# Output projection with the whole of w_out resident and the merged activations streamed per query block through DRAM

A Trainium2 kernel in Tile, reviewed for correctness before it was run.

## The reference

~~~python
import math
import jax, jax.numpy as jnp
from jax import lax
import numpy as np
D_MODEL = 1024
BATCH = 1
SEQ = 1024
DEPTH = 1
N_META = 16
CONV_WIDTH = 3
D_CONV = D_MODEL
CONV_GROUPS = 16
SB_HEAD_DIM = 64
SB_HEADS = 16
D_ATTN = SB_HEADS * SB_HEAD_DIM
N_BRANCH = 2
D_IN = 3 * D_CONV + 3 * D_ATTN + N_BRANCH * D_MODEL
D_FF = 2816
Q_BLOCK = 128
RMS_EPS = 1e-6
kernel_name = "hybrid_shortconv_stickbreaking_convffn_block"
def rms_norm(x, g):
    xf = x.astype(jnp.float32)
    y = xf * lax.rsqrt(jnp.mean(xf * xf, axis=-1, keepdims=True) + RMS_EPS)
    return (y * g.astype(jnp.float32)).astype(x.dtype)
def causal_dwconv(x, w):
    k, c = w.shape
    return lax.conv_general_dilated(
        x, w.reshape(k, 1, c).astype(x.dtype),
        window_strides=(1,), padding=[(k - 1, 0)],
        dimension_numbers=("NWC", "WIO", "NWC"),
        feature_group_count=c)
def stick_breaking_attention(q, k, v):
    seq_len = q.shape[1]
    scale = 1.0 / math.sqrt(q.shape[-1])
    bounds = [(0, N_META)] + [(s, min(s + Q_BLOCK, seq_len))
                              for s in range(N_META, seq_len, Q_BLOCK)]
    outs = []
    for q0, q1 in bounds:
        qb = q[:, q0:q1]
        kb = k[:, :q1]
        vb = v[:, :q1].astype(jnp.float32)
        z = jnp.einsum("bqhd,bkhd->bhqk", qb, kb,
                       preferred_element_type=jnp.float32) * scale
        t_idx = jnp.arange(q0, q1)[:, None]
        s_idx = jnp.arange(q1)[None, :]
        causal = s_idx < t_idx
        log_beta = jax.nn.log_sigmoid(z)
        log_fail = jnp.where(causal, log_beta - z, 0.0)
        survive = lax.cumsum(log_fail, axis=3, reverse=True) - log_fail
        a = jnp.where(causal, jnp.exp(log_beta + survive), 0.0)
        o = jnp.einsum("bhqk,bkhd->bqhd", a, vb)
        outs.append(o.astype(v.dtype))
    return jnp.concatenate(outs, axis=1)
def hybrid_mixer(xn, w_in, conv_w_mix, w_proj_conv, w_proj_attn, b_gate, w_out):
    bsz, seq_len, _ = xn.shape
    h = xn @ w_in
    splits = np.cumsum([D_CONV, D_CONV, D_CONV, D_ATTN, D_ATTN, D_ATTN, D_MODEL])
    b_c, c_c, h_c, q, k, v, g_conv, g_attn = jnp.split(h, list(splits), axis=-1)
    y_conv = b_c * causal_dwconv(c_c * h_c, conv_w_mix)
    branch_conv = y_conv @ w_proj_conv
    hd = (bsz, seq_len, SB_HEADS, SB_HEAD_DIM)
    o = stick_breaking_attention(q.reshape(hd), k.reshape(hd), v.reshape(hd))
    branch_attn = o.reshape(bsz, seq_len, D_ATTN) @ w_proj_attn
    gate_conv = jax.nn.sigmoid(g_conv + b_gate[0])
    gate_attn = jax.nn.sigmoid(g_attn + b_gate[1])
    merged = gate_conv * branch_conv + gate_attn * branch_attn
    return merged @ w_out
def conv_gated_mlp(xn, w_up_gate, conv_w_ffn, w_down):
    u, g = jnp.split(xn @ w_up_gate, 2, axis=-1)
    u = causal_dwconv(u, conv_w_ffn)
    return (jax.nn.gelu(u) * g) @ w_down
def setup_inputs(seed: int = 0) -> dict:
    key = jax.random.key(seed)
    ks = jax.random.split(key, 16)
    f32 = jnp.float32
    def normal(k, shape, scale):
        return jax.random.normal(k, shape, f32) * scale
    def gain(k):
        return 1.0 + normal(k, (DEPTH, D_MODEL), 0.05)
    return {
        "x": normal(ks[0], (BATCH, SEQ, D_MODEL), 1.0),
        "meta_tokens": normal(ks[1], (N_META, D_MODEL), 1.0),
        "g_pre_mix": gain(ks[2]),
        "w_in": normal(ks[3], (DEPTH, D_MODEL, D_IN), D_MODEL ** -0.5),
        "conv_w_mix": normal(ks[4], (DEPTH, CONV_WIDTH, D_CONV), CONV_WIDTH ** -0.5),
        "w_proj_conv": normal(ks[5], (DEPTH, D_CONV, D_MODEL), D_CONV ** -0.5),
        "w_proj_attn": normal(ks[6], (DEPTH, D_ATTN, D_MODEL), D_ATTN ** -0.5),
        "b_gate": normal(ks[7], (DEPTH, N_BRANCH, D_MODEL), 0.02),
        "w_out": normal(ks[8], (DEPTH, D_MODEL, D_MODEL), D_MODEL ** -0.5),
        "g_post_mix": gain(ks[9]),
        "g_pre_ffn": gain(ks[10]),
        "w_up_gate": normal(ks[11], (DEPTH, D_MODEL, 2 * D_FF), D_MODEL ** -0.5),
        "conv_w_ffn": normal(ks[12], (DEPTH, CONV_WIDTH, D_FF), CONV_WIDTH ** -0.5),
        "w_down": normal(ks[13], (DEPTH, D_FF, D_MODEL), D_FF ** -0.5),
        "g_post_ffn": gain(ks[14]),
    }
def reference(x, meta_tokens, g_pre_mix, w_in, conv_w_mix, w_proj_conv, w_proj_attn,
              b_gate, w_out, g_post_mix, g_pre_ffn, w_up_gate, conv_w_ffn, w_down,
              g_post_ffn):
    bsz = x.shape[0]
    meta = jnp.broadcast_to(meta_tokens[None].astype(x.dtype), (bsz, N_META, D_MODEL))
    h = jnp.concatenate([meta, x], axis=1)
    for layer in range(DEPTH):
        mix = hybrid_mixer(rms_norm(h, g_pre_mix[layer]), w_in[layer], conv_w_mix[layer],
                           w_proj_conv[layer], w_proj_attn[layer], b_gate[layer],
                           w_out[layer])
        h = h + rms_norm(mix, g_post_mix[layer])
        ffn = conv_gated_mlp(rms_norm(h, g_pre_ffn[layer]), w_up_gate[layer],
                             conv_w_ffn[layer], w_down[layer])
        h = h + rms_norm(ffn, g_post_ffn[layer])
    return h[:, N_META:, :]
_drawn_inputs = setup_inputs
def setup_inputs(seed=0):
    import zlib
    import numpy as np
    out = dict(_drawn_inputs(seed))
    spreads = {}
    factors = {'b_gate': 8.0}
    for name, (base, spread) in spreads.items():
        noise = np.random.default_rng([zlib.crc32(name.encode()), seed]).standard_normal(out[name].shape)
        drawn = base * np.exp(spread * noise) if base else spread * noise
        out[name] = __import__('jax').numpy.asarray(drawn.astype(out[name].dtype))
    for name, factor in factors.items():
        out[name] = (out[name] * factor).astype(out[name].dtype)
    return out
~~~

## The kernel before

This version passed the check below.

~~~python
from contextlib import ExitStack
import concourse.bass as bass
import concourse.tile as tile
from concourse import mybir
from concourse.masks import make_identity
from concourse._compat import with_exitstack
F32 = mybir.dt.float32
F32R = mybir.dt.float32r
AF = mybir.ActivationFunctionType
ALU = mybir.AluOpType
PSUM = bass.MemoryType.PSUM
P = 128
D = 1024
KB = D // P
NMETA = 16
T0 = 14
NT = 1040
NQ = NT - T0
CH = NQ // 3
QB = CH // 3
NPAIR = 8
DFF = 2816
NFF = DFF // P
EPS = 1e-6
@with_exitstack
def block_kernel(ctx, tc, x, meta_tokens, g_pre_mix, w_in, channels, w_proj_conv,
                 w_proj_attn, w_out, g_post_mix, g_pre_ffn, w_up_gate, w_down,
                 g_post_ffn, out):
    nc = tc.nc
    def pool(name, bufs=1, side="left", space=None):
        kw = dict(name=name, bufs=bufs, reuse_waits="tile")
        if space is not None:
            kw["space"] = space
        else:
            kw["side"] = side
        return tc.tile_pool(**kw)
    const = ctx.enter_context(pool("const"))
    wpool = ctx.enter_context(pool("weights", 2, "right"))
    ident = const.tile([P, P], F32, name="ident")
    make_identity(nc, ident)
    par = const.tile([P, 106], F32, name="par")
    ones_up = const.tile([QB, QB], F32, name="ones_up")
    nc.gpsimd.memset(ones_up, 0.0)
    nc.gpsimd.affine_select(out=ones_up, in_=ones_up, pattern=[[-1, QB]], compare_op=ALU.is_gt,
                            fill=1.0, base=0, channel_multiplier=1)
    o_d = tc.dram_tile([D, NQ], F32, name="o_d")
    y_d = tc.dram_tile([D, NQ], F32, name="y_d")
    gc_d = tc.dram_tile([D, NQ], F32, name="gc_d")
    ga_d = tc.dram_tile([D, NQ], F32, name="ga_d")
    m_d = tc.dram_tile([D, NQ], F32, name="m_d")
    h_d = tc.dram_tile([NQ, D], F32, name="h_d")
    def split(hi, lo, src, lo_engine=None):
        nc.scalar.copy(hi, src)
        (lo_engine or nc.vector).tensor_tensor(lo, src, hi.bitcast(F32), op=ALU.subtract)
    def rstd_of(small, ssq, n):
        v = small.tile([P, 1], F32, name="v", tag="v")
        s = small.tile([P, 1], F32, name="s", tag="s")
        t = small.tile([P, 1], F32, name="t", tag="t")
        v, s, t, ssq = v[:n], s[:n], t[:n], ssq[:n]
        nc.vector.tensor_scalar(v, ssq, 1.0 / D, EPS, op0=ALU.mult, op1=ALU.add)
        nc.scalar.activation(s, v, AF.Sqrt)
        nc.vector.reciprocal(s, s)
        nc.vector.scalar_tensor_tensor(t, s, v, s, op0=ALU.mult, op1=ALU.mult)
        nc.vector.tensor_scalar(t, t, -0.5, 1.5, op0=ALU.mult, op1=ALU.add)
        nc.vector.tensor_tensor(s, s, t, op=ALU.mult)
        return s
    class Dense:
        def __init__(self, pspool, items):
            self.ps = pspool
            self.items = items
            self.raw, self.hl = {}, {}
            self.i, self.gen, self.total, self.later = 0, None, 0, []
        def defer(self, n, fn):
            self.later.append((self.total + n, fn))
        def flush(self, limit=None):
            while self.later and (limit is None or self.later[0][0] <= limit):
                self.later.pop(0)[1]()
        def load(self, i):
            if i < len(self.items) and i not in self.raw and i not in self.hl:
                w = self.items[i][0]
                raw = wpool.tile([P, D], F32, name="raw", tag="raw")
                nc.sync.dma_start(raw, w)
                self.raw[i] = raw
        def prep(self, i):
            if i < len(self.items) and i not in self.hl:
                self.load(i)
                raw = self.raw.pop(i)
                hi = wpool.tile([P, D], F32R, name="whi", tag="whi")
                lo = wpool.tile([P, D], F32R, name="wlo", tag="wlo")
                split(hi, lo, raw, nc.gpsimd)
                self.hl[i] = (hi, lo)
        def run(self, i):
            self.prep(i)
            self.prep(i + 1)
            self.load(i + 2)
            w, src, chunks, evac = self.items[i]
            hi, lo = self.hl[i]
            for ci, (a, n) in enumerate(chunks):
                ps = self.ps.tile([P, 512], F32, name="mm", tag="mm")[:, :n]
                for kb in range(KB):
                    wh = hi[:, kb * P:(kb + 1) * P]
                    wl = lo[:, kb * P:(kb + 1) * P]
                    xh, xl = src(kb, a, n)
                    nc.tensor.matmul(ps, wh, xh, start=(kb == 0), stop=False)
                    nc.tensor.matmul(ps, wh, xl, start=False, stop=False)
                    nc.tensor.matmul(ps, wl, xh, start=False, stop=(kb == KB - 1))
                    if kb < KB - 1:
                        yield
                evac(ci, a, n, ps)
                yield
            del self.hl[i]
        def chunk(self):
            return [self.step() for _ in range(8)][-1]
        def step(self):
            while self.i < len(self.items):
                if self.gen is None:
                    self.gen = self.run(self.i)
                try:
                    next(self.gen)
                    self.total += 1
                    self.flush(self.total)
                    return True
                except StopIteration:
                    self.gen = None
                    self.i += 1
            return False
        def until(self, i):
            while self.i < i and self.step():
                pass
            self.flush()
    def col_block(w, c):
        return w[c]
    psA = ctx.enter_context(ExitStack())
    ps_mm = psA.enter_context(pool("ps_mm", 3, space=PSUM))
    ps_z = psA.enter_context(pool("ps_z", 2, space=PSUM))
    ps_tp = psA.enter_context(pool("ps_tp", 2, space=PSUM))
    ps_av = psA.enter_context(pool("ps_av", 1, space=PSUM))
    xnt_ctx = ctx.enter_context(ExitStack())
    xnt_pool = xnt_ctx.enter_context(pool("xnt"))
    xnT = xnt_pool.tile([P, 2, KB, NT], F32R, name="xnT")
    def to_features(dst_hi, dst_lo, src, n, pp):
        for j in range(2):
            tp = pp.tile([P, 512], F32, name="tp", tag="tp")
            for k in range(4):
                kb = 4 * j + k
                nc.tensor.transpose(tp[:, k * P:k * P + n], src[:n, kb * P:(kb + 1) * P],
                                    ident[:n, :n])
            tv = tp.rearrange("p (k n) -> p k n", k=4)[:, :, :n]
            split(dst_hi[:, 4 * j:4 * j + 4], dst_lo[:, 4 * j:4 * j + 4], tv)
    at_ctx = ctx.enter_context(ExitStack())
    heads = at_ctx.enter_context(pool("heads", 3, "right"))
    work = at_ctx.enter_context(pool("work", 2, "right"))
    def w_mix(k, b):
        return par[:, k * 8 + b:k * 8 + b + 1]
    def bias_gate(k, b):
        return par[:, 24 + k * 8 + b:24 + k * 8 + b + 1]
    def w_ffn(k, b):
        return par[:, 40 + k * NFF + b:40 + k * NFF + b + 1]
    def conv3(dst, src, n, wt):
        nc.scalar.activation(dst, src[:, 2:2 + n], AF.Copy, scale=wt(2))
        nc.vector.scalar_tensor_tensor(dst, src[:, 1:1 + n], wt(1), dst, op0=ALU.mult, op1=ALU.add)
        nc.vector.scalar_tensor_tensor(dst, src[:, 0:n], wt(0), dst, op0=ALU.mult, op1=ALU.add)
    def src_x(kb, a, n):
        return xnT[:, 0, kb, a:a + n], xnT[:, 1, kb, a:a + n]
    CH_Q = [(T0, CH), (T0 + CH, CH), (T0 + 2 * CH, CH)]
    CH_C = [(T0 - 2, CH + 2), (T0 + CH, CH), (T0 + 2 * CH, CH)]
    CH_K = [(0, T0 + CH), (T0 + CH, CH), (T0 + 2 * CH, CH)]
    QH, QL, KK, V = {}, {}, {}, {}
    def item_q(p):
        def evac(ci, a, n, ps):
            if ci == 0:
                QH[p] = [heads.tile([P, NQ], F32R, name="qh", tag="qh") for _ in range(2)]
                QL[p] = [heads.tile([P, NQ], F32R, name="ql", tag="ql") for _ in range(2)]
                for h in range(2):
                    z0 = 64 * (1 - h)
                    nc.gpsimd.memset(QL[p][h][z0:z0 + 64, :].bitcast(F32), 0.0)
            c = slice(a - T0, a - T0 + n)
            for h in range(2):
                own, other = slice(64 * h, 64 * h + 64), slice(64 - 64 * h, 128 - 64 * h)
                hi, lo = QH[p][h], QL[p][h]
                nc.scalar.copy(hi[own, c], ps[own])
                nc.vector.tensor_copy(hi[other, c], ps[own])
                nc.vector.tensor_tensor(lo[own, c], ps[own], hi[own, c].bitcast(F32), op=ALU.subtract)
        return (col_block(w_in, 24 + p), src_x, CH_Q, evac)
    def item_k(p):
        def evac(ci, a, n, ps):
            if ci == 0:
                KK[p] = [heads.tile([P, NT], F32R, name="kk", tag="kk") for _ in range(2)]
            c = slice(a, a + n)
            for h in range(2):
                own, other = slice(64 * h, 64 * h + 64), slice(64 - 64 * h, 128 - 64 * h)
                k = KK[p][h]
                nc.scalar.copy(k[own, c], ps[own])
                nc.vector.tensor_tensor(k[other, c], ps[own], k[own, c].bitcast(F32), op=ALU.subtract)
        return (col_block(w_in, 32 + p), src_x, CH_K, evac)
    def item_v(p):
        st = {}
        def evac(ci, a, n, ps):
            if ci == 0:
                st["vt"] = work.tile([P, NT], F32, name="vt", tag="wk", bufs=4)
            vt = st["vt"]
            nc.scalar.copy(vt[:, a:a + n], ps)
            if ci < 2:
                return
            vv = heads.tile([P, 9, 2, P], F32R, name="vv", tag="vv", bufs=2)
            V[p] = vv
            def tokens(k0, kn, m):
                tp = ps_tp.tile([P, 512], F32, name="tp", tag="tp")
                for k in range(kn):
                    s0 = (k0 + k) * P
                    nc.tensor.transpose(tp[:m, k * P:(k + 1) * P], vt[:, s0:s0 + m], ident)
                tv = tp[:m, :kn * P].rearrange("p (k h d) -> p k h d", k=kn, h=2)
                split(vv[:m, k0:k0 + kn, :, 0:64], vv[:m, k0:k0 + kn, :, 64:128], tv)
            dense.defer(1, lambda: tokens(0, 4, P))
            dense.defer(2, lambda: tokens(4, 4, P))
            dense.defer(3, lambda: tokens(8, 1, 16))
        return (col_block(w_in, 40 + p), src_x, CH_K, evac)
    def items_conv(cb):
        st = {}
        def evac_c(ci, a, n, ps):
            if ci == 0:
                st["c"] = work.tile([P, NT], F32, name="cc", tag="wk", bufs=4)
            nc.scalar.copy(st["c"][:, a - 12:a - 12 + n], ps)
        def evac_h(ci, a, n, ps):
            c = st["c"][:, a - 12:a - 12 + n]
            nc.vector.tensor_tensor(c, c, ps, op=ALU.mult)
            if ci == 2:
                st["y"] = work.tile([P, NT], F32, name="yy", tag="wk", bufs=4)
                conv3(st["y"][:, :NQ], st["c"], NQ, lambda k: w_mix(k, cb))
        def evac_b(ci, a, n, ps):
            y = st["y"][:, a - T0:a - T0 + n]
            nc.vector.tensor_tensor(y, y, ps, op=ALU.mult)
            if ci == 2:
                nc.sync.dma_start(y_d[cb * P:(cb + 1) * P, :], st["y"][:, :NQ])
        return [(col_block(w_in, 8 + cb), src_x, CH_C, evac_c),
                (col_block(w_in, 16 + cb), src_x, CH_C, evac_h),
                (col_block(w_in, cb), src_x, CH_Q, evac_b)]
    def item_gate(which, ob):
        st = {}
        def evac(ci, a, n, ps):
            if ci == 0:
                st["g"] = gate_pool().tile([P, NT], F32, name="gt", tag="wk", bufs=gp["n"])
            g = st["g"]
            nc.scalar.activation(g[:, a - T0:a - T0 + n], ps, AF.Sigmoid, bias=bias_gate(which, ob))
            if ci == 2:
                nc.sync.dma_start((gc_d, ga_d)[which][ob * P:(ob + 1) * P, :], g[:, :NQ])
        return (col_block(w_in, 48 + 8 * which + ob), src_x, CH_Q, evac)
    gp = {"p": work, "n": 4}
    def gate_pool():
        return gp["p"]
    COST1, COST2 = (726.0, 1752.0, 2778.0), (1000.0, 1900.0, 2800.0)
    def stage1(p, h, g):
        res = []
        qh, ql, kk = QH[p][h], QL[p][h], KK[p][h]
        nk_end = P + QB * (3 * g + 2)
        for b in range(3 * g, 3 * g + 3):
            nk = P + QB * b
            q0 = QB * b
            fl = work.tile([P, NT], F32, name="fl", tag="fl")[:QB]
            be = work.tile([P, NT], F32, name="be", tag="be", bufs=6)[:QB]
            nch = -(-nk // 512)
            wch = 2 * (-(-nk // (2 * nch)))
            c0 = 0
            while c0 < nk:
                n = min(wch, nk - c0)
                z = ps_z.tile([P, 512], F32, name="z", tag="z")[:QB, :n]
                nc.tensor.matmul(z, qh[:, q0:q0 + QB], kk[:, c0:c0 + n], start=True, stop=False)
                nc.tensor.matmul(z, ql[:, q0:q0 + QB], kk[:, c0:c0 + n], start=False, stop=True)
                nc.scalar.activation(fl[:, c0:c0 + n], z, AF.Sigmoid, scale=-0.125)
                nc.scalar.activation(be[:, c0:c0 + n], z, AF.Sigmoid, scale=0.125)
                c0 += n
                if late:
                    late.pop(0)()
                if c0 < nk:
                    yield n
            def weights(fl=fl, be=be, nk=nk):
                nc.vector.tensor_tensor(fl[:, nk - QB:nk], fl[:, nk - QB:nk], ones_up, op=ALU.max)
                nc.vector.tensor_tensor_scan(fl[:, :nk][:, ::-1], fl[:, :nk][:, ::-1],
                                             fl[:, :nk][:, ::-1], 1.0, op0=ALU.mult, op1=ALU.min)
                nc.gpsimd.tensor_tensor(be[:, 0:nk - 1], be[:, 0:nk - 1], fl[:, 1:nk], op=ALU.mult)
                nc.gpsimd.affine_select(out=be[:, nk - QB:nk], in_=be[:, nk - QB:nk],
                                        pattern=[[-1, QB]], compare_op=ALU.is_gt, fill=0.0,
                                        base=0, channel_multiplier=1)
                pad = min(P * (-(-nk // P)), nk_end)
                if pad > nk:
                    nc.gpsimd.memset(be[:, nk:pad], 0.0)
            late.append(weights)
            res.append((be, nk))
            if len(res) == 3:
                units[(p, h, g)] = res
            yield n
    def stage2(p, h, g):
        blocks = units.pop((p, h, g))
        vv = V[p]
        nk_end = blocks[-1][1]
        nkb = -(-nk_end // P)
        av = ps_av.tile([P, 512], F32, name="av", tag="av")[:, :CH]
        pend = []
        def products(kb, n, off, ah, al):
            w = vv[:n, kb, h, :]
            nc.tensor.matmul(av[:, off:], w, ah[:n, off:], start=(kb == 0), stop=False)
            nc.tensor.matmul(av[:, off:], w, al[:n, off:], start=False, stop=(kb == nkb - 1))
        unit = COST2[g] / (nkb + 3)
        for kb in range(nkb):
            n = min(P, nk_end - kb * P)
            js = [j for j in range(3) if blocks[j][1] > kb * P]
            off = QB * js[0]
            tp = ps_tp.tile([P, 512], F32, name="tp", tag="tp")
            for j in js:
                nc.tensor.transpose(tp[:n, QB * j:QB * (j + 1)], blocks[j][0][:, kb * P:kb * P + n],
                                    ident[:QB, :QB])
            ah = work.tile([P, CH], F32R, name="ah", tag="ah", bufs=4)
            al = work.tile([P, CH], F32R, name="al", tag="al", bufs=4)
            split(ah[:n, off:], al[:n, off:], tp[:n, off:CH])
            pend.append((kb, n, off, ah, al))
            if len(pend) > 2:
                products(*pend.pop(0))
            yield unit
        while pend:
            products(*pend.pop(0))
            yield unit
        if (h, g) == (0, 0):
            OT[p] = work.tile([P, NT], F32, name="ot", tag="wk", bufs=4)
        ot = OT[p]
        tmp = work.tile([P, CH], F32, name="otmp", tag="otmp")
        a, b = (0, 64) if h == 0 else (64, 0)
        nc.scalar.copy(tmp[a:a + 64], av[b:b + 64])
        nc.vector.tensor_tensor(ot[a:a + 64, CH * g:CH * (g + 1)], av[a:a + 64], tmp[a:a + 64],
                                op=ALU.add)
        if (h, g) == (1, 2):
            nc.sync.dma_start(o_d[p * P:(p + 1) * P, :], ot[:, :NQ])
        yield unit
    units, OT, late = {}, {}, []
    gate_items = [item_gate(1, ob) for ob in range(8)] + [item_gate(0, ob) for ob in range(8)]
    n_gate = [1, 1, 1, 1, 1, 1, 1, 4]
    items, marks = [], []
    items += [item_v(0), item_q(0), item_k(0)]
    gi = 0
    for p in range(NPAIR):
        items += items_conv(p)
        for _ in range(n_gate[p]):
            items.append(gate_items[gi])
            gi += 1
        if p + 1 < NPAIR:
            items += [item_v(p + 1), item_q(p + 1), item_k(p + 1)]
        marks.append(len(items))
    items += gate_items[gi:]
    n_gates = len(items)
    dense = Dense(ps_mm, items)
    def start_items(x_block):
        gens = [dense.run(0), dense.run(1)]
        def chunk(i, n):
            for _ in range(n):
                next(gens[i], None)
        for c in range(3):
            for b in range(3):
                x_block(3 * c + b)
                if c > 0 and b < 2:
                    chunk(b, 8)
        chunk(0, 9)
        chunk(1, 9)
    with ExitStack() as p0:
        small = p0.enter_context(pool("p0s", 4, "right"))
        gb = work.tile([P, NT], F32, name="gb", tag="wk", bufs=4)[:, :D]
        junk = work.tile([P, NT], F32, name="junk", tag="wk", bufs=4)[:, :D]
        warm = small.tile([P, 1], F32, name="warm", bufs=1)
        nc.vector.memset(warm, 1.0)
        nc.scalar.activation(warm, warm, AF.Sqrt)
        xts = {}
        def x_load(b):
            n = P if b < 8 else 16
            xt = work.tile([P, NT], F32, name="xt", tag="be", bufs=6)[:, :D]
            if b == 0:
                nc.sync.dma_start(xt[:NMETA, :], meta_tokens)
                nc.sync.dma_start(xt[NMETA:, :], x[:P - NMETA, :])
            elif b < 9:
                nc.sync.dma_start(xt[:n, :], x[P * b - NMETA:P * b - NMETA + n, :])
            xts[b] = xt
        def x_block(b):
            if b + 3 < 9:
                x_load(b + 3)
            n = P if b < 8 else 16
            xt = xts[b]
            xn = work.tile([P, NT], F32, name="xn", tag="fl")[:, :D]
            ssq = small.tile([P, 1], F32, name="ssq", tag="ssq")
            nc.scalar.activation((xn if b < 2 else junk)[:n], xt[:n], AF.Square, accum_out=ssq[:n])
            r = rstd_of(small, ssq, n)
            if b < 3:
                nc.vector.scalar_tensor_tensor(xn[:n], xt[:n], r, gb[:n], op0=ALU.mult, op1=ALU.mult)
            else:
                nc.gpsimd.tensor_tensor(xn[:n], xt[:n], gb[:n], op=ALU.mult)
                nc.vector.tensor_scalar(xn[:n], xn[:n], r, None, op0=ALU.mult)
            to_features(xnT[:, 0, :, b * P:b * P + n], xnT[:, 1, :, b * P:b * P + n], xn, n, ps_tp)
        x_load(0)
        nc.sync.dma_start(gb, g_pre_mix.partition_broadcast(P))
        x_load(1)
        x_load(2)
        dense.load(0)
        dense.load(1)
        nc.sync.dma_start(par, channels)
        start_items(x_block)
    dense.i, dense.total = 2, 48
    dense.until(3)
    LAG = 2500.0
    units_in_order = [(p, h, g) for p in range(NPAIR) for h in range(2) for g in range(3)]
    cost1, cost2 = COST1, COST2
    total1, total2 = 16 * sum(cost1), 16 * sum(cost2)
    pair1 = 2 * sum(cost1)
    def stream1():
        for u in units_in_order:
            for c in stage1(*u):
                yield c, u
    def stream2():
        for u in units_in_order:
            for c in stage2(*u):
                yield c, u
    s1, s2 = stream1(), stream2()
    done1, done2, n1, n2 = 0.0, 0.0, 0, 0
    ends1, t = [], 0.0
    for u in units_in_order:
        t += cost1[u[2]]
        ends1.append(t)
    ends2, t = [], 0.0
    for u in units_in_order:
        t += cost2[u[2]]
        ends2.append(t)
    cur, credit = 0, 0.0
    ratio = 1.0 + total2 / total1
    while True:
        pick2 = done2 / total2 <= done1 / total1
        if n2 < len(ends1) and done1 < min(ends1[n2] + LAG, total1):
            pick2 = False
        if n1 >= len(ends1) or n1 >= n2 + 2:
            pick2 = True
        got = next(s2 if pick2 else s1, None)
        if got is None:
            break
        cost = got[0]
        if cur < NPAIR:
            left = max((pair1 * (cur + 1) - done1) * ratio, cost)
            credit += cost * (24 * marks[cur] - dense.total) / left
            while credit >= 1.0 and dense.i < marks[cur]:
                dense.step()
                credit -= 1.0
        else:
            dense.step()
        if pick2:
            done2 += cost
            while n2 < len(ends2) and done2 >= ends2[n2] - 0.5:
                n2 += 1
        else:
            done1 += cost
            while n1 < len(ends1) and done1 >= ends1[n1] - 0.5:
                n1 += 1
            if n1 >= len(ends1):
                late.pop(0)()
            if cur < NPAIR and done1 >= pair1 * (cur + 1) - 0.5:
                dense.until(marks[cur])
                cur, credit = cur + 1, 0.0
    at_ctx.close()
    slots_r = ctx.enter_context(ExitStack())
    slotA = ctx.enter_context(pool("slotA", 1, "right"))
    slots_bc = ctx.enter_context(ExitStack())
    slotB = slots_bc.enter_context(pool("slotB", 1, "right"))
    slotC = slots_bc.enter_context(pool("slotC", 1, "right"))
    s_ctx = ctx.enter_context(ExitStack())
    sw = s_ctx.enter_context(pool("sw", 2, "right"))
    gp["p"], gp["n"] = sw, 2
    def slot_tile(pl, name):
        return pl.tile([P, 2, KB, CH], F32R, name=name, tag="t")
    def load_split(tiles, src_d, kb):
        raw = sw.tile([P, NT], F32, name="ld", tag="ld")
        nc.sync.dma_start(raw[:, :NQ], src_d[kb * P:(kb + 1) * P, :])
        for c in range(3):
            split(tiles[c][:, 0, kb, :], tiles[c][:, 1, kb, :], raw[:, c * CH:(c + 1) * CH])
    yT = [slot_tile(pl, "yT") for pl in (slotA, slotB, slotC)]
    k = 0
    for _ in range(3 * (n_gates - dense.i)):
        if k < 8:
            load_split(yT, y_d, k)
            k += 1
        dense.chunk()
    while k < 8:
        load_split(yT, y_d, k)
        k += 1
    xnt_ctx.close()
    slots_de = ctx.enter_context(ExitStack())
    slotD = slots_de.enter_context(pool("slotD"))
    slotE = slots_de.enter_context(pool("slotE"))
    slots_f = ctx.enter_context(ExitStack())
    slotF = slots_f.enter_context(pool("slotF"))
    wq_ctx = ctx.enter_context(ExitStack())
    oT = [slot_tile(pl, "oT") for pl in (slotD, slotE, slotF)]
    CH3 = [(0, CH), (CH, CH), (2 * CH, CH)]
    def src_of(tiles):
        def src(kb, a, n):
            c = a // CH
            t, o = tiles[c], a - c * CH
            return t[:, 0, kb, o:o + n], t[:, 1, kb, o:o + n]
        return src
    def item_pc(ob):
        st = {}
        def evac(ci, a, n, ps):
            if ci == 0:
                st["g"] = sw.tile([P, NT], F32, name="gcl", tag="wk")
                nc.sync.dma_start(st["g"][:, :NQ], gc_d[ob * P:(ob + 1) * P, :])
            g = st["g"]
            nc.vector.tensor_tensor(g[:, a:a + n], g[:, a:a + n], ps, op=ALU.mult)
            if ci == 2:
                nc.sync.dma_start(m_d[ob * P:(ob + 1) * P, :], g[:, :NQ])
        return (col_block(w_proj_conv, ob), src_of(yT), CH3, evac)
    mT = []
    def item_pa(ob):
        st = {}
        def evac(ci, a, n, ps):
            if ci == 0:
                if ob == 0:
                    mT.extend(slot_tile(pl, "mT") for pl in (slotA, slotB, slotC))
                st["g"] = sw.tile([P, NT], F32, name="gal", tag="wk")
                st["m"] = sw.tile([P, NT], F32, name="ml", tag="ld")
                nc.sync.dma_start(st["g"][:, :NQ], ga_d[ob * P:(ob + 1) * P, :])
                nc.sync.dma_start(st["m"][:, :NQ], m_d[ob * P:(ob + 1) * P, :])
            g, m = st["g"][:, a:a + n], st["m"][:, a:a + n]
            nc.vector.tensor_tensor(g, g, ps, op=ALU.mult)
            nc.gpsimd.tensor_tensor(g, g, m, op=ALU.add)
            split(mT[ci][:, 0, ob, :], mT[ci][:, 1, ob, :], g)
        return (col_block(w_proj_attn, ob), src_of(oT), CH3, evac)
    items += [item_pc(ob) for ob in range(8)] + [item_pa(ob) for ob in range(8)]
    xn2 = []
    CHU = [(0, CH), (CH, CH), (2 * CH, CH)]
    CHG = [(2, CH - 2), (CH, CH), (2 * CH, CH)]
    k = 0
    for _ in range(24):
        dense.chunk()
        if k < 8:
            load_split(oT, o_d, k)
            k += 1
    wq = wq_ctx.enter_context(pool("wq", 2))
    def load_wq(qt):
        hi = wq.tile([P, KB, 256], F32R, name="wqh", tag="wqh")
        lo = wq.tile([P, KB, 256], F32R, name="wql", tag="wql")
        for hf in range(2):
            raw = wpool.tile([P, D], F32, name="raw", tag="raw")
            rv = raw.rearrange("p (k n) -> p k n", k=KB)
            nc.sync.dma_start(raw, w_out[2 * qt + hf])
            split(hi[:, :, hf * P:(hf + 1) * P], lo[:, :, hf * P:(hf + 1) * P], rv, nc.gpsimd)
        return hi, lo
    wqs = []
    for i in range(24):
        dense.chunk()
        if i == 21:
            wqs.append(load_wq(0))
    s_ctx.close()
    psA.close()
    psB = ctx.enter_context(ExitStack())
    ps_mm2 = psB.enter_context(pool("ps_mm2", 3, space=PSUM))
    ps_tp2 = psB.enter_context(pool("ps_tp2", 2, space=PSUM))
    ps_o = psB.enter_context(pool("ps_o", 3, space=PSUM))
    o_ctx = ctx.enter_context(ExitStack())
    ow = o_ctx.enter_context(pool("ow", 1, "right"))
    osml = o_ctx.enter_context(pool("osml", 4, "right"))
    g_post = ow.tile([P, D], F32, name="g_post")
    g_pre2 = ow.tile([P, D], F32, name="g_pre2")
    nc.sync.dma_start(g_post, g_post_mix.partition_broadcast(P))
    nc.sync.dma_start(g_pre2, g_pre_ffn.partition_broadcast(P))
    xn2 = [slot_tile(slotD, "xn2"), slot_tile(slotE, "xn2")]
    wk = slotF.tile([P, 2, KB, CH], F32, name="owork", tag="t").rearrange("p a k n -> p (a k n)")
    ring = [wk[:, i * D:(i + 1) * D] for i in range(5)]
    ring.append(ow.tile([P, D], F32, name="ring5"))
    ff_items, act, conv_in = [], {}, {}
    dense3 = Dense(ps_mm2, ff_items)
    def out_block(b, qt, hi, lo, ssq):
        ps = ps_o.tile([P, 512], F32, name="po", tag="po")[:QB, :256]
        c, o = b // 3, (b % 3) * QB
        for kb in range(KB):
            mh = mT[c][:, 0, kb, o:o + QB]
            ml = mT[c][:, 1, kb, o:o + QB]
            nc.tensor.matmul(ps, mh, hi[:, kb, :], start=(kb == 0), stop=False)
            nc.tensor.matmul(ps, ml, hi[:, kb, :], start=False, stop=False)
            nc.tensor.matmul(ps, mh, lo[:, kb, :], start=False, stop=(kb == KB - 1))
        cs = slice(qt * 256, (qt + 1) * 256)
        dst = ring[b % 6][:QB, cs]
        sq = ow.tile([P, 256], F32, name="sq", tag="sq")
        nc.scalar.activation(sq[:QB], ps, AF.Square, accum_out=ssq[:QB, qt:qt + 1])
        nc.vector.tensor_tensor(dst, ps, g_post[:QB, cs], op=ALU.mult)
    def post_block(b, ssq):
        t = b * QB
        h = ring[b % 6][:QB]
        xv = ow.tile([P, D], F32, name="xv", tag="xv", bufs=2)[:QB]
        if b == 0:
            nc.sync.dma_start(xv[0:2], meta_tokens[T0:NMETA, :])
            nc.sync.dma_start(xv[2:], x[0:QB - 2, :])
        else:
            nc.sync.dma_start(xv, x[t - 2:t - 2 + QB, :])
        s0 = osml.tile([P, 1], F32, name="s0", tag="s0")
        nc.vector.reduce_sum(s0[:QB], ssq[:QB], axis=mybir.AxisListType.X)
        r = rstd_of(osml, s0, QB)
        nc.vector.scalar_tensor_tensor(h, h, r, xv, op0=ALU.mult, op1=ALU.add)
        nc.sync.dma_start(h_d[t:t + QB, :], h)
        s2 = osml.tile([P, 1], F32, name="s2", tag="s2")
        nc.scalar.activation(xv, h, AF.Square, accum_out=s2[:QB])
        r2 = rstd_of(osml, s2, QB)
        nc.vector.scalar_tensor_tensor(h, h, r2, g_pre2[:QB], op0=ALU.mult, op1=ALU.mult)
        def transposed():
            c, o = b // 3, (b % 3) * QB
            if b == 6:
                xn2.append(slot_tile(slotA, "xn2"))
            to_features(xn2[c][:, 0, :, o:o + QB], xn2[c][:, 1, :, o:o + QB], h, QB, ps_tp2)
        to_transpose.append(transposed)
    ffn = {}
    def item_u(fb):
        def evac(ci, a, n, ps):
            if ci == 0:
                conv_in[fb] = (wk[:, 3072 + fb * NQ:3072 + (fb + 1) * NQ] if fb < 2 else
                               ffn["u"].tile([P, NQ], F32, name="u", tag="u"))
            u = conv_in[fb]
            nc.scalar.copy(u[:, a:a + n], ps)
            if ci == 2:
                cv = ffn["u"].tile([P, D], F32, name="cv", tag="cv")
                conv3(cv, u, D, lambda k: w_ffn(k, fb))
                nc.scalar.activation(cv, cv, AF.Gelu_apprx_tanh)
                conv_in[fb] = cv
        return (col_block(w_up_gate, fb), src_of(xn2), CHU, evac)
    def item_g(fb):
        def evac(ci, a, n, ps):
            if ci == 0:
                act[fb] = (ffn["p"].tile([P, D], F32R, name="ahi", tag="ahi", bufs=4),
                           ffn["p"].tile([P, D], F32R, name="alo", tag="alo", bufs=4))
            ah, al = act[fb]
            c = slice(a - 2, a - 2 + n)
            cv = conv_in[fb][:, c]
            nc.vector.tensor_tensor(cv, cv, ps, op=ALU.mult)
            split(ah[:, c], al[:, c], cv)
        return (col_block(w_up_gate, NFF + fb), src_of(xn2), CHG, evac)
    NG = NFF // 2
    for gi in range(NG):
        ff_items += [item_u(2 * gi), item_u(2 * gi + 1), item_g(2 * gi), item_g(2 * gi + 1)]
    to_transpose = []
    DEFER = 3
    sums = {}
    for qi in range(8):
        qt = qi % 4
        hi, lo = wqs.pop(0)
        if qi < 7:
            wqs.append(load_wq((qi + 1) % 4))
        blocks = range(6) if qi < 4 else range(6, 9)
        for b in blocks:
            if qt == 0:
                sums[b] = osml.tile([P, 4], F32, name="sums", tag="sums", bufs=9)
            out_block(b, qt, hi, lo, sums[b])
            if qi == 6 and b == 6:
                dense3.load(0)
            if qi == 7 and b == 6:
                dense3.prep(0)
                dense3.load(1)
            if to_transpose and len(to_transpose) >= (DEFER if qt == 3 else 1):
                to_transpose.pop(0)()
            if qt == 3:
                post_block(b, sums[b])
    first = [dense3.run(0), dense3.run(1)]
    for g in (first[0], first[0], first[1], first[1]):
        for _ in range(8):
            next(g)
        if to_transpose:
            to_transpose.pop(0)()
    o_ctx.close()
    wq_ctx.close()
    slots_f.close()
    slots_bc.close()
    fu = ctx.enter_context(pool("fu", 2, "right"))
    fp = ctx.enter_context(pool("ffn", 2))
    fsml = ctx.enter_context(pool("fsml", 4))
    ffn["p"], ffn["u"] = fp, fu
    accs = [fp.tile([P, D], F32, name=f"acc{i}", bufs=1) for i in range(8)]
    def down_weights(fb, pl, tag, engine):
        raw = wpool.tile([P, D], F32, name="raw", tag="raw")
        nc.sync.dma_start(raw, w_down[fb * P:(fb + 1) * P, :])
        hi = pl.tile([P, D], F32R, name=tag + "hi", tag=tag + "hi")
        lo = pl.tile([P, D], F32R, name=tag + "lo", tag=tag + "lo")
        split(hi, lo, raw, engine)
        return hi, lo
    ssqs = {}
    def down(gi, wd):
        last = gi == NG - 2
        nj = len(wd)
        for tb in range(8):
            if last:
                ssqs[tb] = fsml.tile([P, 2], F32, name="fs", tag="fs")
            for hf in range(2):
                if last and hf:
                    ps = ps_mm2.tile([P, 512], F32, name="mm", tag="mm")
                else:
                    ps = ps_o.tile([P, 512], F32, name="po", tag="po")
                c = slice(hf * 512, (hf + 1) * 512)
                for j in range(nj):
                    ah, al = act[2 * gi + j]
                    hi, lo = wd[j]
                    th, tl = ah[:, tb * P:(tb + 1) * P], al[:, tb * P:(tb + 1) * P]
                    nc.tensor.matmul(ps, th, hi[:, c], start=(j == 0), stop=False)
                    nc.tensor.matmul(ps, tl, hi[:, c], start=False, stop=False)
                    nc.tensor.matmul(ps, th, lo[:, c], start=False, stop=(j == nj - 1))
                a = accs[tb][:, c]
                if gi == 0:
                    nc.vector.tensor_copy(a, ps)
                else:
                    nc.vector.tensor_tensor(a, a, ps, op=ALU.add)
                if last:
                    sq = fu.tile([P, NQ], F32, name="sq", tag="u")[:, :512]
                    nc.scalar.activation(sq, a, AF.Square, accum_out=ssqs[tb][:, hf:hf + 1])
                    eng = nc.vector if (tb == 7 and hf) else nc.gpsimd
                    eng.tensor_tensor(a, a, g_post2[:, c], op=ALU.mult)
            yield tb
    def ffn_steps(gi):
        if gi == 0:
            for g in first:
                for _ in range(9):
                    next(g, None)
                yield
            dense3.i = 2
        for _ in range(6 if gi == 0 else 12):
            dense3.chunk()
            yield
    pend, wd = None, []
    for gi in range(NG):
        for s, _ in enumerate(ffn_steps(gi)):
            if s == 3:
                g0 = gi if gi < NG - 2 else NG - 2
                if gi != NG - 2:
                    wd = [down_weights(2 * g0 + j, fp, "d", nc.gpsimd) for j in range(2)]
            if gi == NG - 1 and s == 9:
                wd.append(down_weights(2 * gi, wpool, "w", nc.vector))
            if pend is not None and s >= 1:
                next(pend, None)
        pend = down(gi, wd) if gi < NG - 2 else None
    wd.append(down_weights(2 * NG - 1, wpool, "w", nc.vector))
    pend = down(NG - 2, wd)
    g_post2 = fu.tile([P, NQ], F32, name="g_post2", tag="u")[:, :D]
    nc.sync.dma_start(g_post2, g_post_ffn.partition_broadcast(P))
    hbs = []
    def load_h(tb):
        if tb < 8:
            pl, tag = ((wpool, "raw"), (fu, "cv"))[tb % 2]
            hb = pl.tile([P, D], F32, name="hb", tag=tag)
            nc.sync.dma_start(hb, h_d[2 + tb * P:2 + (tb + 1) * P, :])
            hbs.append(hb)
    load_h(0)
    load_h(1)
    load_h(2)
    for tb in pend:
        load_h(tb + 3)
        a, hb, s0 = accs[tb], hbs[tb], ssqs[tb]
        nc.vector.tensor_tensor(s0[:, 0:1], s0[:, 0:1], s0[:, 1:2], op=ALU.add)
        r = rstd_of(fsml, s0[:, 0:1], P)
        for hf in range(2):
            c = slice(hf * 512, (hf + 1) * 512)
            nc.vector.scalar_tensor_tensor(a[:, c], a[:, c], r, hb[:, c], op0=ALU.mult, op1=ALU.add)
            (nc.sync if hf else nc.scalar).dma_start(out[tb * P:(tb + 1) * P, c], a[:, c])
_OUTS = [((1024, 1024), "float32")]
def _blocks(w):
    import numpy as np
    k, n = w.shape
    return np.ascontiguousarray(
        w.reshape(k // P, P, n // P, P).transpose(2, 1, 0, 3).reshape(n // P, P, k))
def _layout(inputs):
    import numpy as np
    a = {name: np.asarray(v) for name, v in inputs.items()}
    a = {name: v if name == "meta_tokens" else v[0] for name, v in a.items()}
    rows = [a[name].reshape(-1, P) for name in ("conv_w_mix", "b_gate", "conv_w_ffn")]
    return {
        "x": a["x"],
        "meta_tokens": a["meta_tokens"],
        "g_pre_mix": a["g_pre_mix"],
        "w_in": _blocks(a["w_in"]),
        "channels": np.concatenate(rows, axis=0).T,
        "w_proj_conv": _blocks(a["w_proj_conv"]),
        "w_proj_attn": _blocks(a["w_proj_attn"]),
        "w_out": _blocks(a["w_out"]),
        "g_post_mix": a["g_post_mix"],
        "g_pre_ffn": a["g_pre_ffn"],
        "w_up_gate": _blocks(a["w_up_gate"]),
        "w_down": a["w_down"],
        "g_post_ffn": a["g_post_ffn"],
    }
def kernel(**inputs):
    import numpy as _np
    import concourse.bacc as _bacc
    import concourse.tile as _tile
    from concourse import mybir as _mybir
    from concourse.bass_utils import run_bass_kernel_spmd as _run
    nc = _bacc.Bacc("TRN2", target_bir_lowering=False, num_devices=1)
    arrays, args = {}, []
    for name, a in _layout(inputs).items():
        a = _np.ascontiguousarray(a)
        arrays[f"in_{name}_dram"] = a
        args.append(nc.dram_tensor(f"in_{name}_dram", a.shape, _mybir.dt.from_np(a.dtype), kind="ExternalInput").ap())
    for i, (shape, dtype) in enumerate(_OUTS):
        dt = _mybir.dt.from_np(_np.dtype(dtype))
        args.append(nc.dram_tensor(f"out_{i}_dram", shape, dt, kind="ExternalOutput").ap())
    with _tile.TileContext(nc) as tc:
        block_kernel(tc, *args)
    r = _run(nc, [arrays], core_ids=[0])
    return _np.asarray(r.results[0]["out_0_dram"]).reshape(1, 1024, 1024)
~~~

## The change

The output projection used to hold all merged activations in three slots and stream w_out in quarters, twice over. This version swaps the roles. The split w_out is loaded once into slots A, B and C while the attention projection runs. The merged rows are kept per 114-token block: two blocks go straight to SBUF, and seven go through a DRAM tile and are reloaded one block ahead. Each block then finishes its full row at once, so the output ring shrinks to two rows and the normalised result can stay in slots D, E and F for the FFN.

~~~diff
--- before.py
+++ after.py
@@ -47,8 +47,9 @@
     y_d = tc.dram_tile([D, NQ], F32, name="y_d")
     gc_d = tc.dram_tile([D, NQ], F32, name="gc_d")
     ga_d = tc.dram_tile([D, NQ], F32, name="ga_d")
     m_d = tc.dram_tile([D, NQ], F32, name="m_d")
+    mm_d = tc.dram_tile([7, P, KB * QB], F32, name="mm_d")
     h_d = tc.dram_tile([NQ, D], F32, name="h_d")
     def split(hi, lo, src, lo_engine=None):
         nc.scalar.copy(hi, src)
         (lo_engine or nc.vector).tensor_tensor(lo, src, hi.bitcast(F32), op=ALU.subtract)
@@ -457,13 +458,12 @@
             if cur < NPAIR and done1 >= pair1 * (cur + 1) - 0.5:
                 dense.until(marks[cur])
                 cur, credit = cur + 1, 0.0
     at_ctx.close()
-    slots_r = ctx.enter_context(ExitStack())
-    slotA = ctx.enter_context(pool("slotA", 1, "right"))
-    slots_bc = ctx.enter_context(ExitStack())
-    slotB = slots_bc.enter_context(pool("slotB", 1, "right"))
-    slotC = slots_bc.enter_context(pool("slotC", 1, "right"))
+    slots_abc = ctx.enter_context(ExitStack())
+    slotA = slots_abc.enter_context(pool("slotA", 1, "right"))
+    slotB = slots_abc.enter_context(pool("slotB", 1, "right"))
+    slotC = slots_abc.enter_context(pool("slotC", 1, "right"))
     s_ctx = ctx.enter_context(ExitStack())
     sw = s_ctx.enter_context(pool("sw", 2, "right"))
     gp["p"], gp["n"] = sw, 2
     def slot_tile(pl, name):
@@ -486,11 +486,11 @@
     xnt_ctx.close()
     slots_de = ctx.enter_context(ExitStack())
     slotD = slots_de.enter_context(pool("slotD"))
     slotE = slots_de.enter_context(pool("slotE"))
-    slots_f = ctx.enter_context(ExitStack())
-    slotF = slots_f.enter_context(pool("slotF"))
-    wq_ctx = ctx.enter_context(ExitStack())
+    slotF = slots_de.enter_context(pool("slotF"))
+    m_ctx = ctx.enter_context(ExitStack())
+    mpool = m_ctx.enter_context(pool("mblk", 2))
     oT = [slot_tile(pl, "oT") for pl in (slotD, slotE, slotF)]
     CH3 = [(0, CH), (CH, CH), (2 * CH, CH)]
     def src_of(tiles):
         def src(kb, a, n):
@@ -508,23 +508,32 @@
             nc.vector.tensor_tensor(g[:, a:a + n], g[:, a:a + n], ps, op=ALU.mult)
             if ci == 2:
                 nc.sync.dma_start(m_d[ob * P:(ob + 1) * P, :], g[:, :NQ])
         return (col_block(w_proj_conv, ob), src_of(yT), CH3, evac)
-    mT = []
+    mb = {}
+    def m_tile(b):
+        mb[b] = mpool.tile([P, 2, KB, QB], F32R, name="mb", tag="mb")
+        return mb[b]
     def item_pa(ob):
         st = {}
         def evac(ci, a, n, ps):
             if ci == 0:
-                if ob == 0:
-                    mT.extend(slot_tile(pl, "mT") for pl in (slotA, slotB, slotC))
                 st["g"] = sw.tile([P, NT], F32, name="gal", tag="wk")
                 st["m"] = sw.tile([P, NT], F32, name="ml", tag="ld")
                 nc.sync.dma_start(st["g"][:, :NQ], ga_d[ob * P:(ob + 1) * P, :])
                 nc.sync.dma_start(st["m"][:, :NQ], m_d[ob * P:(ob + 1) * P, :])
             g, m = st["g"][:, a:a + n], st["m"][:, a:a + n]
             nc.vector.tensor_tensor(g, g, ps, op=ALU.mult)
             nc.gpsimd.tensor_tensor(g, g, m, op=ALU.add)
-            split(mT[ci][:, 0, ob, :], mT[ci][:, 1, ob, :], g)
+            if ci == 0:
+                for b in range(2):
+                    t = mb.get(b)
+                    if t is None:
+                        t = m_tile(b)
+                    split(t[:, 0, ob, :], t[:, 1, ob, :], g[:, b * QB:(b + 1) * QB])
+            if ci == 2:
+                gv = st["g"][:, 2 * QB:NQ].rearrange("p (b n) -> p b n", n=QB)
+                nc.sync.dma_start(mm_d[:, :, ob * QB:(ob + 1) * QB].rearrange("b p n -> p b n"), gv)
         return (col_block(w_proj_attn, ob), src_of(oT), CH3, evac)
     items += [item_pc(ob) for ob in range(8)] + [item_pa(ob) for ob in range(8)]
     xn2 = []
     CHU = [(0, CH), (CH, CH), (2 * CH, CH)]
@@ -534,23 +543,26 @@
         dense.chunk()
         if k < 8:
             load_split(oT, o_d, k)
             k += 1
-    wq = wq_ctx.enter_context(pool("wq", 2))
-    def load_wq(qt):
-        hi = wq.tile([P, KB, 256], F32R, name="wqh", tag="wqh")
-        lo = wq.tile([P, KB, 256], F32R, name="wql", tag="wql")
-        for hf in range(2):
-            raw = wpool.tile([P, D], F32, name="raw", tag="raw")
-            rv = raw.rearrange("p (k n) -> p k n", k=KB)
-            nc.sync.dma_start(raw, w_out[2 * qt + hf])
-            split(hi[:, :, hf * P:(hf + 1) * P], lo[:, :, hf * P:(hf + 1) * P], rv, nc.gpsimd)
-        return hi, lo
-    wqs = []
+    w_o = [slot_tile(pl, "w_o") for pl in (slotA, slotB, slotC)]
+    wo_raw = {}
+    def load_wo(i):
+        wo_raw[i] = wpool.tile([P, D], F32, name="raw", tag="raw")
+        nc.sync.dma_start(wo_raw[i], w_out[i])
+    def split_wo(i):
+        rv = wo_raw.pop(i).rearrange("p (k n) -> p k n", k=KB)
+        for c in range(3):
+            a, e = max(i * P, c * CH), min((i + 1) * P, (c + 1) * CH, D)
+            if a < e:
+                o = slice(a - c * CH, e - c * CH)
+                split(w_o[c][:, 0, :, o], w_o[c][:, 1, :, o], rv[:, :, a - i * P:e - i * P], nc.gpsimd)
     for i in range(24):
+        if i % 3 == 0:
+            load_wo(i // 3)
         dense.chunk()
-        if i == 21:
-            wqs.append(load_wq(0))
+        if i % 3 == 1:
+            split_wo(i // 3)
     s_ctx.close()
     psA.close()
     psB = ctx.enter_context(ExitStack())
     ps_mm2 = psB.enter_context(pool("ps_mm2", 3, space=PSUM))
@@ -562,31 +574,36 @@
     g_post = ow.tile([P, D], F32, name="g_post")
     g_pre2 = ow.tile([P, D], F32, name="g_pre2")
     nc.sync.dma_start(g_post, g_post_mix.partition_broadcast(P))
     nc.sync.dma_start(g_pre2, g_pre_ffn.partition_broadcast(P))
-    xn2 = [slot_tile(slotD, "xn2"), slot_tile(slotE, "xn2")]
-    wk = slotF.tile([P, 2, KB, CH], F32, name="owork", tag="t").rearrange("p a k n -> p (a k n)")
-    ring = [wk[:, i * D:(i + 1) * D] for i in range(5)]
-    ring.append(ow.tile([P, D], F32, name="ring5"))
+    xn2 = [slot_tile(pl, "xn2") for pl in (slotD, slotE, slotF)]
     ff_items, act, conv_in = [], {}, {}
     dense3 = Dense(ps_mm2, ff_items)
-    def out_block(b, qt, hi, lo, ssq):
-        ps = ps_o.tile([P, 512], F32, name="po", tag="po")[:QB, :256]
-        c, o = b // 3, (b % 3) * QB
+    rows = {}
+    def load_m(b):
+        if b in mb or b > 8:
+            return
+        raw = mpool.tile([P, KB, QB], F32, name="mraw", tag="mraw")
+        nc.sync.dma_start(raw, mm_d[b - 2].rearrange("p (k n) -> p k n", k=KB))
+        t = m_tile(b)
+        split(t[:, 0], t[:, 1], raw)
+    def out_chunk(b, c, ssq):
+        n = min(CH, D - c * CH)
+        ps = ps_o.tile([P, 512], F32, name="po", tag="po")[:QB, :n]
+        m = mb[b]
         for kb in range(KB):
-            mh = mT[c][:, 0, kb, o:o + QB]
-            ml = mT[c][:, 1, kb, o:o + QB]
-            nc.tensor.matmul(ps, mh, hi[:, kb, :], start=(kb == 0), stop=False)
-            nc.tensor.matmul(ps, ml, hi[:, kb, :], start=False, stop=False)
-            nc.tensor.matmul(ps, mh, lo[:, kb, :], start=False, stop=(kb == KB - 1))
-        cs = slice(qt * 256, (qt + 1) * 256)
-        dst = ring[b % 6][:QB, cs]
-        sq = ow.tile([P, 256], F32, name="sq", tag="sq")
-        nc.scalar.activation(sq[:QB], ps, AF.Square, accum_out=ssq[:QB, qt:qt + 1])
-        nc.vector.tensor_tensor(dst, ps, g_post[:QB, cs], op=ALU.mult)
+            mh, ml = m[:, 0, kb, :], m[:, 1, kb, :]
+            wh, wl = w_o[c][:, 0, kb, :n], w_o[c][:, 1, kb, :n]
+            nc.tensor.matmul(ps, mh, wh, start=(kb == 0), stop=False)
+            nc.tensor.matmul(ps, ml, wh, start=False, stop=False)
+            nc.tensor.matmul(ps, mh, wl, start=False, stop=(kb == KB - 1))
+        cs = slice(c * CH, c * CH + n)
+        sq = ow.tile([P, CH], F32, name="sq", tag="sq")
+        nc.scalar.activation(sq[:QB, :n], ps, AF.Square, accum_out=ssq[:QB, c:c + 1])
+        nc.vector.tensor_tensor(rows[b][:QB, cs], ps, g_post[:QB, cs], op=ALU.mult)
     def post_block(b, ssq):
         t = b * QB
-        h = ring[b % 6][:QB]
+        h = rows[b][:QB]
         xv = ow.tile([P, D], F32, name="xv", tag="xv", bufs=2)[:QB]
         if b == 0:
             nc.sync.dma_start(xv[0:2], meta_tokens[T0:NMETA, :])
             nc.sync.dma_start(xv[2:], x[0:QB - 2, :])
@@ -602,17 +619,18 @@
         r2 = rstd_of(osml, s2, QB)
         nc.vector.scalar_tensor_tensor(h, h, r2, g_pre2[:QB], op0=ALU.mult, op1=ALU.mult)
         def transposed():
             c, o = b // 3, (b % 3) * QB
-            if b == 6:
-                xn2.append(slot_tile(slotA, "xn2"))
             to_features(xn2[c][:, 0, :, o:o + QB], xn2[c][:, 1, :, o:o + QB], h, QB, ps_tp2)
         to_transpose.append(transposed)
     ffn = {}
     def item_u(fb):
         def evac(ci, a, n, ps):
             if ci == 0:
-                conv_in[fb] = (wk[:, 3072 + fb * NQ:3072 + (fb + 1) * NQ] if fb < 2 else
+                if fb == 0:
+                    wk = slotC.tile([P, 2, KB, CH], F32, name="owork", tag="t")
+                    ffn["wk"] = wk.rearrange("p a k n -> p (a k n)")
+                conv_in[fb] = (ffn["wk"][:, fb * NQ:(fb + 1) * NQ] if fb < 2 else
                                ffn["u"].tile([P, NQ], F32, name="u", tag="u"))
             u = conv_in[fb]
             nc.scalar.copy(u[:, a:a + n], ps)
             if ci == 2:
@@ -635,39 +653,30 @@
     NG = NFF // 2
     for gi in range(NG):
         ff_items += [item_u(2 * gi), item_u(2 * gi + 1), item_g(2 * gi), item_g(2 * gi + 1)]
     to_transpose = []
-    DEFER = 3
-    sums = {}
-    for qi in range(8):
-        qt = qi % 4
-        hi, lo = wqs.pop(0)
-        if qi < 7:
-            wqs.append(load_wq((qi + 1) % 4))
-        blocks = range(6) if qi < 4 else range(6, 9)
-        for b in blocks:
-            if qt == 0:
-                sums[b] = osml.tile([P, 4], F32, name="sums", tag="sums", bufs=9)
-            out_block(b, qt, hi, lo, sums[b])
-            if qi == 6 and b == 6:
-                dense3.load(0)
-            if qi == 7 and b == 6:
-                dense3.prep(0)
-                dense3.load(1)
-            if to_transpose and len(to_transpose) >= (DEFER if qt == 3 else 1):
-                to_transpose.pop(0)()
-            if qt == 3:
-                post_block(b, sums[b])
+    for b in range(9):
+        load_m(b + 1)
+        rows[b] = ow.tile([P, D], F32, name="row", tag="row", bufs=2)
+        sums = osml.tile([P, 3], F32, name="sums", tag="sums")
+        for c in range(3):
+            out_chunk(b, c, sums)
+        if to_transpose:
+            to_transpose.pop(0)()
+        if b == 7:
+            dense3.load(0)
+            dense3.prep(0)
+            dense3.load(1)
+        post_block(b, sums)
     first = [dense3.run(0), dense3.run(1)]
     for g in (first[0], first[0], first[1], first[1]):
         for _ in range(8):
             next(g)
         if to_transpose:
             to_transpose.pop(0)()
     o_ctx.close()
-    wq_ctx.close()
-    slots_f.close()
-    slots_bc.close()
+    slots_abc.close()
+    m_ctx.close()
     fu = ctx.enter_context(pool("fu", 2, "right"))
     fp = ctx.enter_context(pool("ffn", 2))
     fsml = ctx.enter_context(pool("fsml", 4))
     ffn["p"], ffn["u"] = fp, fu
~~~

## The check

The check is the build for the chip, then a run in the instruction-level simulator with its race detector on. The run must end, and the outputs must be finite and agree with the reference within bounds. The ways it can end:

A. it passes
B. a data race: two accesses to the same memory (SBUF, PSUM or DRAM) that nothing orders, a PSUM bank conflict among them
C. a semaphore race: a wait that different increments can meet, or an increment or clear that is not ordered with a wait and can change what the wait sees
D. deadlock or hang: instructions wait on each other for ever, whether the build finds the cycle, the simulator stops, or the run times out
E. NaN or inf turns up in an output or on the way
F. wrong values: finite, but they differ from the reference by more than the check allows
G. a read of memory that was never written or still holds another tile's data, or an access out of bounds
H. the build refuses the kernel: no space, an operand or instruction that the hardware rules do not allow, or a check of the builder such as low-precision accumulation
I. the chip stops the program with an error

## The review, before the run

**Merged blocks (`mb`, `mm_d`).** `item_pa` writes blocks 0 and 1 at `ci == 0`, from columns 0 to 227 of `g`. Chunk 0 covers columns 0 to 341, so these are finished.
- At `ci == 2` the DMA takes columns 228 to 1025. That is 798 = 7·114, and it fills `mm_d[0..6]` at offset `ob*QB`.
- `load_m(b)` reads `mm_d[b - 2]` as `(k n)`, which is the same layout. `b > 8` returns early, so the index stays in 0..6.
- Each reload depends on eight strided DRAM writes. All are traced earlier, and `mm_d` is a tracked DRAM tile. The transposed view `"b p n -> p b n"` is new to this kernel, so the ordering rests on the overlap tracker seeing it.

**`mb` slots (2).** `load_m(2)` is traced at b=1 and needs `mb[0]`, last read by `out_chunk(0, *)` at b=0. `load_m(3)` at b=2 needs `mb[1]`, and so on. Each release precedes the need.

**`raw` slots (2).** `Dense.run(i)` splits raw i+1 before loading i+2, so dense work holds at most one. `load_wo` holds one, from i%3==0 until `split_wo` at i%3==1. The total never exceeds two.

**w_out.** `_blocks` puts `w[kb*128+p, i*128+n]` at `[i][p][kb*128+n]`.
- `split_wo` cuts at 342 and 684. For example, i=2 gives 86 + 42 columns and i=5 gives 44 + 84.
- Chunk widths in `out_chunk` are 342, 342 and 340, all even and within one bank. Columns 340 and 341 of `w_o[2]` are never written and never read, because of `:n`.
- yT is last read by the final `item_pc` chunk, before the first `split_wo`.

**Rows and transposes.** `rows` has two slots. `rows[b]` is last read by `transposed(b)`, popped in iteration b+1 before `out_chunk(b+2)` writes. Block 8 is popped after the first chunk of `first[0]`. xn2[2] is read only by chunk 2, which runs later in `ffn_steps(0)`. `sums` has three columns, all written before `reduce_sum`.

**xn2 in D, E and F.** oT is last read by `item_pa`. The 24 + 24 chunks exactly exhaust the sixteen items, so D, E and F are free by `transposed(0)`.

**`wk` in slotC.** It is created in `item_u(0)` at ci=0, before `slots_abc.close()`, and used after the close. The earlier kernel used its slotF `wk` the same way.
- `fu` takes about 16.4 KB from the right, inside old slotA, so it misses `wk`.
- `ffn` spans about 82 KB and does reach old slotC.
- Its earliest writes are the `ahi`/`alo` of `item_g(0)` and the down weights at s=3. Both are traced after `conv3` of item 1 at s=1, the last read of `wk`, so the wait has no cycle.
- `prep(2)`, traced before item 0 finishes, is the same pattern as before.

**Space.** In the output phase, in bytes per partition: const 1440, weights 24576, six slots 131328, mblk 21888, ow 25952, osml 768. The sum is 205952. The earlier version needed about 212.5 KB at this point and fitted. The FFN phase is unchanged in total, at about 190.6 KB. Pools close top-first on each side: `o_ctx`, then `slots_abc` on the right, and `m_ctx` on the left.

**PSUM.** The banks are 3 + 2 + 3 = 8. Each `out_chunk` has its own bank, `start` at kb 0 and `stop` at kb 7. The ScalarE and VectorE reads of one bank are as before, and Tile orders them.

**Numerics.** The three-product split and the sum of squares are the same; only the chunking differs. `post_block` still stores `h` before scaling it in place.

Least trusted places: dependency tracking of the strided `mm_d` writes against block reads, and `wk` outliving its pool.

A 0.87, B 0.03, C 0.01, D 0.03, E 0.01, F 0.01, G 0.02, H 0.02, I 0.00

Forecast: A

## The result

The version passed the check.

## An earlier try

An earlier version of this change deadlocked:

~~~text
DeadlockException: Deadlock detected!
Tile mm_14534 (needed by I-14535, InstMatmult from kernel.py::105) is waiting for a slot of tag 'mm' (without tag= or offset=, a tile's tag is its name) of pool 'ps_mm2' (bufs=3); all of that tag's slots are held by mm_14430, mm_14460, mm_14500.
Tile raw_14746 (needed by I-14747, InstDMACopy from kernel.py::83) is waiting for a slot of tag 'raw' (without tag= or offset=, a tile's tag is its name) of pool 'weights' (bufs=2); all of that tag's slots are held by raw_14532, raw_14624.
Tile whi_14620 (needed by I-14622, InstTensorCopy from kernel.py::54) is waiting for a slot of tag 'whi' (without tag= or offset=, a tile's tag is its name) of pool 'weights' (bufs=2); all of that tag's slots are held by whi_14424, whi_14528.
If the tiles on a line above must be live at the same time, raise bufs= for their tag or give some of them another tag.
  line 808, in kernel: with _tile.TileContext(nc) as tc:
~~~

From that version to this one:

~~~diff
--- before.py
+++ after.py
@@ -627,7 +627,7 @@
         def evac(ci, a, n, ps):
             if ci == 0:
                 if fb == 0:
-                    wk = slotA.tile([P, 2, KB, CH], F32, name="owork", tag="t")
+                    wk = slotC.tile([P, 2, KB, CH], F32, name="owork", tag="t")
                     ffn["wk"] = wk.rearrange("p a k n -> p (a k n)")
                 conv_in[fb] = (ffn["wk"][:, fb * NQ:(fb + 1) * NQ] if fb < 2 else
                                ffn["u"].tile([P, NQ], F32, name="u", tag="u"))
~~~

## Why

**The place an earlier try decides: `wk` outlives its pool.** `wk` holds the conv inputs of FFN items 0 and 1. It is created in `item_u(0)`, before `slots_abc.close()`, and `conv3` still reads it after the close, when `fu` and `ffn` take over the memory.
- `fu` is the next right-side pool above `weights`. Its tags `u` and `cv`, two buffers each, take about 16.4 KB from the end where slotA (21888 bytes) lay. It therefore falls wholly inside old slotA and misses slotC.
- With `wk` in slotA, `cv` of item 0 needs memory that `wk` still holds. `wk` is released only after all its readers, the `conv3` calls of items 0 and 1, and the first of these is the code that writes `cv`. The instruction waits for itself.

**The deadlock message fits this by count.** Number tiles and instructions in code order, with 24 matmuls per chunk.
- After `mm_14430` come 24 matmuls and five entries, up to 14459. That matches `item_g` at `ci == 0`: two tiles, one product, two split instructions.
- After `mm_14460` come 24 matmuls and fifteen entries. Three are the evacuation and twelve are the two `down_weights` calls at `s == 3` of `gi == 0`.
- So `mm_14430`, `mm_14460` and `mm_14500` are the three chunks of `item_g(0)`. `mm_14534` is the first chunk of the next item, `item_g(1)`.

In code order `conv3` of items 0 and 1 comes first, then the three holders, then the waiter. The holders are freed by `nc.vector.tensor_tensor(cv, cv, ps, op=ALU.mult)`, which needs the `cv` that was never written. The `whi` and `raw` lines follow from the stalled matmuls. The message names neither `wk` nor `cv`, so that link is inferred. The only line changed afterwards was `wk = slotC.tile(...)`, and that version passed.

**Why slotC is safe.** By the sizes, and assuming about 208 KiB usable, `ffn` reaches old slotC from the left. Any `ffn` tile there must wait for `wk`.
- The first `ffn` writes are `ahi`/`alo` in `item_g(0)` and the down weights at `s == 3`.
- Both are traced after `conv3` of item 1 (`s == 1`), the last reader of `wk`, and that `conv3` needs nothing from `ffn`. The wait ends.

**Merged blocks through DRAM.** `nc.sync.dma_start(mm_d[:, :, ob * QB:(ob + 1) * QB]...)` stores 798 = 7·114 columns, and `load_m` reads `mm_d[b - 2]` for b from 2 to 8. All eight stores are traced before the first reload. The clean race detector shows that the transposed destination view was ordered against the reads. An index of `mm_d[b]` would have read the wrong block and run out of range; not run.

**Two-slot rings.** `load_m(b + 1)` is traced after the last matmul on `mb[b - 1]`. For b up to 7, `transposed(b)` is popped in trip b+1, before `rows[b + 2]` is written. Deferring it by even one more trip would leave `rows[b]` live when its slot is next wanted; not run.

**w_out in A, B and C.** Columns are cut at 342, 684 and 1024. `n = min(CH, D - c * CH)` keeps the reads off the two unwritten columns of the third slot.

**Not settled.** No run put `wk` in slotB. The addresses of individual `ffn` tags are not printed.

## On a chip

Each contiguous run stored to `mm_d` is 114 fp32 values, or 456 bytes; the Trainium skill's "DMA: Bandwidth & Descriptors" gives 512 bytes as the least for line rate, with read-modify-write below it. The simulator pass leaves the real cost of these stores open.

## The review in hindsight

The review was right, and the step that carried it is "`fu` takes about 16.4 KB from the right, inside old slotA, so it misses `wk`". That compares the new pool's size and side with the slot that outlives its pool. The earlier try shows that the choice of slot was the line between passing and deadlock, since the same code with slotA stalled.

The second half was needed too: `ffn` does reach slotC, and the review closed that by placing the first `ahi`/`alo` and down-weight writes after `conv3` of item 1. It also named "`wk` outliving its pool" among the least trusted places. No real flaw shows in its steps.

## What to carry to other kernels

When a tile is still read after its pool closes, find by bytes and side which later pool lands on it. Then, with `reuse_waits="tile"` as here, check whether any instruction that reads the old tile, or one that such a reader needs first, writes a tile of the new pool on the old tile's bytes; if so, it waits for itself. A deadlock report may list only queues that backed up behind the stall, so count instruction numbers back to the held tiles and ask what their release needs.
